# A change to a kernel

A Trainium2 kernel in raw Bass. Each change is traced through the code before it is run; then its result is given, and at the end why.

## The inputs

From the reference program:

~~~python
D_MODEL = 1024
BATCH = 1
SEQ = 256
DEPTH = 2
DEC_BATCH = 8
DEC_SEQ = 4
PAST_LEN = 2048
PAGE_SIZE = 128
GLA_HEADS = 4
GLA_DK = 64
GLA_DV = 128
GLA_RANK = 16
GLA_TAU = 16.0
GLA_CHUNK = 64
GMLP_GROUPS = 4
GMLP_WIDTH = 512
GMLP_CHUNK = 128
CONV_WIDTH = 512
CONV_K = 31
SWA_HEADS = 8
SWA_KV_HEADS = 2
SWA_GROUP = SWA_HEADS // SWA_KV_HEADS
SWA_HEAD_DIM = 64
WINDOW = 128
ROPE_DIM = SWA_HEAD_DIM // 4
ROPE_THETA = 500000.0
N_BRANCH = 4
BRANCH_WIDTH = 512
FFN_HIDDEN = ((8 * D_MODEL // 3 + 255) // 256) * 256
IN_SPLITS = (GLA_HEADS * GLA_DK, GLA_HEADS * GLA_DK, GLA_HEADS * GLA_DV, GLA_HEADS * GLA_DV, GLA_RANK,
             GMLP_WIDTH, GMLP_WIDTH, CONV_WIDTH, CONV_WIDTH,
             SWA_HEADS * SWA_HEAD_DIM, SWA_KV_HEADS * SWA_HEAD_DIM, SWA_KV_HEADS * SWA_HEAD_DIM)
IN_COLS = sum(IN_SPLITS)
NORM_EPS = 1e-6
LN_EPS = 1e-5
kernel_name = "hybrid_gla_gmlp_conv_swa_step"
~~~

The reference program's inputs, by name, type and shape:

~~~text
x_prompt: float32 [1, 256, 1024]
x_sample: float32 [8, 4, 1024]
state_gla: float32 [2, 8, 4, 64, 128]
state_conv: float32 [2, 8, 30, 512]
cache_swa_k: float32 [2, 8, 128, 2, 64]
cache_swa_v: float32 [2, 8, 128, 2, 64]
norm1_g: float32 [2, 1024]
w_in: float32 [2, 1024, 4368]
b_in: float32 [2, 4368]
w_alpha2: float32 [2, 16, 256]
b_alpha: float32 [2, 256]
gla_norm_g: float32 [2, 128]
gmlp_ln_g: float32 [2, 512]
gmlp_ln_b: float32 [2, 512]
w_spatial: float32 [2, 4, 128, 128]
b_spatial: float32 [2, 4, 128]
conv_w: float32 [2, 31, 512]
conv_b: float32 [2, 512]
conv_ln_g: float32 [2, 512]
conv_ln_b: float32 [2, 512]
q_norm_g: float32 [2, 64]
k_norm_g: float32 [2, 64]
sinks: float32 [2, 8]
w_gate: float32 [2, 1024, 4096]
b_gate: float32 [2, 4096]
w_branch: float32 [2, 4, 512, 1024]
w_out: float32 [2, 1024, 1024]
norm2_g: float32 [2, 1024]
w_gate_up: float32 [2, 1024, 5632]
w_down: float32 [2, 2816, 1024]
~~~

## The kernel

This version passes the check below. Parts that the changes do not touch are left out, as marked.

~~~python
import math
from contextlib import ExitStack
import concourse.bass as bass
import numpy as np
from concourse import mybir
DEPTH, D_MODEL, SEQ, DEC_B, DEC_T, PAST = 2, 1024, 256, 8, 4, 2048
WIN, HD, CONV_K, CONV_W = 128, 64, 31, 512
FFN = 2816
IN_COLS = 4368
P = 128
TS = DEC_B * DEC_T
T = SEQ + TS
KC = D_MODEL // P
HC = FFN // P
NSEG = SEQ // 64
# ... lines 16 to 18 left out
C_A, C_G, D_Q, D_K, D_V, A_Q, A_K, A_V, A_R, B_U, B_V = 0, 4, 8, 12, 13, 14, 16, 18, 22, 26, 30
NZ = 34
# ... lines 21 to 25 left out
G0 = Z0 + NZ
# ... lines 27 to 56 left out
for _name, _n in (("eps6", 1), ("eps5", 1), ("heads", TS), ("of_head", P), ("ident", P), ("upper", P), ("band", 2 * P),
                  ("new", 2 * (P + TS)), ("seg", T), ("cos", T), ("sin", T),
                  ("gla", 64), ("gla_s", TS), ("of_b", 4 * DEC_B), ("of_4", 2), ("rep", TS), ("spread", P)):
    CONST_AT[_name] = _cols
    _cols += _n
CONSTS = _cols
# ... lines 63 to 77 stand in the diff
UNSCALED = 5
X_SPLIT = KC - 1
FIRST_CONSTS = CONST_AT["heads"]
# ... lines 81 to 86 stand in the diff
def bank_of(t):
    return t % 2 if t < TB else (t - TB) % 4
def turn_of(t):
    return t // 2 if t < TB else (t - TB) // 4 + (TB // 2 if bank_of(t) < 2 else 0)
def trunk_program(nc, dram):
# ... lines 92 to 94 left out
    with ctx:
# ... lines 96 to 101 left out
        zg = nc.alloc_sbuf_tensor_at("zg", [P, NZ + 4 * KC, T], f32, offset=over_at)
# ... lines 103 to 114 left out
        work = sb("work", [6144])
# ... lines 116 to 121 left out
        w_a2 = sb("w_a2", [2 * P])
# ... lines 123 to 133 left out
        lr = sb("lr", [T])
# ... lines 135 to 137 left out
        ps = ctx.enter_context(nc.psum_tensor("ps", [P, 8, 512], f32))
        def p(name, i=0, n=1):
            at = PARAM_AT[name] + i
            return prm[:, at:at + n]
        def c(name, n=None, i=0):
            at = CONST_AT[name] + i
            return cst[:, at:at + (n or P)]
# ... lines 145 to 147 left out
        sq5 = work[:, 0:5 * T].rearrange("p (c t) -> p c t", t=T)
        r5 = work[:, 5 * T:10 * T].rearrange("p (c t) -> p c t", t=T)
        prob = work[:, 0:3072]
        prob_t = work[:, 3072:6144]
        prob0 = prob[:, 0:1024].rearrange("p (h k) -> p h k", k=P)
        prob1 = prob[:, 1024:3072].rearrange("p (h k) -> p h k", k=2 * P)
        prob0_t = prob_t[:, 0:1024].rearrange("p (h k) -> p h k", k=P)
# ... lines 155 to 167 stand in the diff
        k_tok = work[:, 2816:3328].rearrange("p (a n) -> p a n", a=2)
        k_tok_s = work[:, 3328:3584]
        att_s = work[:, 3584:3712].rearrange("p (h i) -> p h i", h=4)
# ... lines 171 to 173 left out
        old_out = work[:, 2048:2304]
# ... lines 175 to 202 left out
        dve_link, act_link = sem("dve_link"), sem("act_link")
        x_in = [sem(f"x_in{i}") for i in range(4)]
        raw0_in, hi_half, lo_half = sem("raw0_in"), sem("hi_half"), sem("lo_half")
        const_in, prm_in, w_lr_in, small_in, hist_in, kv_in, state_in = (
            sem(n) for n in ("const_in", "prm_in", "w_lr_in", "small_in", "hist_in", "kv_in", "state_in"))
# ... lines 208 to 210 left out
        def E(name):
            if name not in ev:
                ev[name] = sem(name)
            return ev[name]
        def steps_of(place):
            def at(step):
                while place[0] < STEP[step]:
                    yield
# ... lines 219 to 243 left out
        def _(sp):
            def row(name, i):
                return dram[name][i:i + 1].rearrange("a p n -> (a p) n")
            def load(src, g, units):
                slot = g % RING
                if g >= RING:
                    wait_lo(sp, g - RING)
                sp.dma_start(raw[:, slot, 0:units * UNIT], src).then_inc(raw_in[slot], 16)
            def params(l):
                sp.dma_start(prm[:, :], row("params", l)).then_inc(prm_in, 16)
# ... lines 254 to 256 left out
            def small_loads(l, i):
                if i == 0:
                    sp.dma_start(w_lr[:, :, :], row("w_lr", l).rearrange("p (c n) -> p c n", n=32)).then_inc(w_lr_in, 16)
# ... lines 260 to 263 left out
                elif i == 2:
                    sp.dma_start(w_a2[:, :], row("w_a2", l)).then_inc(small_in, 16)
                    sp.dma_start(w_sp[:, :, :], row("w_sp", l).rearrange("p (g t) -> p g t", g=4)).then_inc(small_in, 16)
                    sp.dma_start(b_sp[:, :, :], row("b_sp", l).rearrange("p (g t) -> p g t", g=4)).then_inc(small_in, 16)
                elif i == 3:
                    sp.dma_start(k_hist, row("k_hist", l)).then_inc(kv_in, 16)
                elif i == 4:
                    sp.dma_start(kv[:, 1024:2048], row("v_hist", l)).then_inc(kv_in, 16)
# ... lines 272 to 281 left out
            for l in range(DEPTH):
                g0 = l * BLOCKS
                for b in range(NZ):
# ... lines 285 to 288 left out
                    if b in (24, 30):
                        old, new = ("cache_k", "k_sample") if b == 24 else ("cache_v", "v_sample")
                        sp.dma_start(dram[new][l:l + 1].rearrange("a b t n -> (a b) t n")[:, 0:WIN - DEC_T, :],
                                     dram[old][l:l + 1].rearrange("a b t n -> (a b) t n")[:, DEC_T:WIN, :])\
                            .then_inc(cached, 16)
                def value_rows(q):
                    for j in range(4):
# ... lines 296 to 307 stand in the diff
                    load(row("w_out", l * KC + b), g0 + O0 + b, 8)
                sp.wait_ge(E("gv_done"), 4 * (l + 1))
                sp.dma_start(row("gmlp_v", l).rearrange("p (c t) -> p c t", c=4), z[:, B_V:B_V + 4, SEQ:T]).then_inc(stored, 16)
                sp.wait_ge(E("state_done"), l + 1)
                sp.dma_start(row("gla_prompt", l), state[:, :, :].rearrange("p a v -> p (a v)")).then_inc(stored, 16)
                sp.wait_ge(E("state_s_done"), l + 1)
                sp.dma_start(row("gla_sample", l), kv[:, :]).then_inc(stored, 16)
                sp.wait_ge(E("conv_h"), l + 1)
                sp.dma_start(row("conv_prompt", l).rearrange("p (c t) -> p c t", c=4), hist_p[:, :, SEQ:SEQ + HIST]).then_inc(stored, 16)
                sp.dma_start(row("conv_sample", l), hist_s[:, :, :, :].rearrange("p c b t -> p (c b t)")).then_inc(stored, 16)
                sp.wait_ge(E("qk_done"), l + 1)
                sp.dma_start(row("k_prompt", l), z[:, D_K, WIN:SEQ]).then_inc(stored, 16)
                sp.wait_ge(E("qk_sq"), l + 1)
                sp.dma_start(row("v_prompt", l), z[:, D_V, WIN:SEQ]).then_inc(stored, 16)
# ... lines 322 to 342 left out
        def _(pe):
# ... lines 344 to 363 left out
            def mixers(l, l1):
# ... lines 365 to 376 left out
                for k in range(KC):
                    part = slice(32 * (k % 4), 32 * (k % 4) + 32)
                    mm = pe.matmul(ps[part, 6, 0:T], w_lr[:, k, :], sq[:, k, :], start=k < 4, stop=k >= 4)
                mm.then_inc(E("lr_sums"), 1)
# ... lines 381 to 398 stand in the diff
                pe.transpose(ps[0:TS, 6, 3 * P:4 * P], z[:, D_K, SEQ:T], c("ident")).then_inc(E("tok_turned"), 1)
                for j in range(4):
                    for kvh in range(2):
                        r = slice(64 * kvh, 64 * kvh + 64)
# ... lines 403 to 405 left out
                for half in range(2):
                    if half:
# ... lines 408 to 410 left out
                        for b in range(DEC_B):
                            g = slice(TS * (b % 4), TS * (b % 4) + TS)
                            col = (b // 4) * (P + TS)
                            pe.matmul(ps[g, 6, col:col + P], q_smp[:, b, :], k_hist[:, b * P:(b + 1) * P], start=True, stop=True)
                        for b in range(DEC_B):
                            g = slice(TS * (b % 4), TS * (b % 4) + TS)
                            col = (b // 4) * (P + TS) + P
                            mm = pe.matmul(ps[g, 6, col:col + TS], q_smp[:, b, :], z[:, D_K, SEQ:T], start=True, stop=True)
                        mm.then_inc(E("smp_scores"), 1)
# ... lines 420 to 427 left out
                yield from at("probs_s_turned")
                pe.wait_ge(E("probs_s"), l1)
                for h in range(2):
                    pe.transpose(ps[:, 6, h * P:(h + 1) * P], prob_s[:, h, 0:P], c("ident"))
# ... lines 432 to 444 stand in the diff
                for kvh in range(2):
                    r = slice(64 * kvh, 64 * kvh + 64)
# ... lines 447 to 449 left out
                for b in range(DEC_B):
                    for kvh in range(2):
                        r = slice(64 * kvh, 64 * kvh + 64)
                        at_b = 32 * (b % 4) + 16 * kvh
                        mm = pe.matmul(out[r, b], v_hist[:, b, r],
                                       prob_st[:, b // 4, at_b:at_b + 16].rearrange("p (j t) -> p j t", j=4),
                                       start=False, stop=b == DEC_B - 1, skip_group_check=True)
                mm.then_inc(E("smp_pv"), 1)
# ... lines 458 to 464 stand in the diff
                for turn in range(9):
                    for q in range(4):
                        keys = [(0, k) for k in range(q + 1)] + [(1, k) for k in range(q, q + 5)]
                        if turn >= len(keys):
                            continue
                        rows = slice(TS * q, TS * q + TS)
# ... lines 471 to 481 left out
                mm.then_inc(E("prompt_pv"), 1)
                yield from at("v_turn")
                pe.wait_ge(E("smp_od"), l1)
# ... lines 485 to 488 left out
                pe.wait_ge(E("prompt_od"), l1)
# ... lines 490 to 494 left out
                pe.wait_ge(E("v_copied"), l1)
                pe.wait_ge(E("k_neg_done"), l1)
                for hp in range(2):
                    for ch in range(0, NSEG, 2):
                        for par in range(2):
                            r = slice(64 * par, 64 * par + 64)
                            for odd in range(2):
                                tok = slice((ch + odd) * 64, (ch + odd) * 64 + 64)
                                col = (hp * 2 + ch // 2) * 64
# ... lines 504 to 510 left out
                mm.then_inc(E("att_in"), 1)
                yield from at("k_turn")
                pe.wait_ge(E("k_last_done"), l1)
# ... lines 514 to 524 left out
                pe.wait_ge(E("k_copied"), l1)
                for h in range(4):
                    for a in range(2):
# ... lines 528 to 542 stand in the diff
                    out = ps[:, 2 + ch // 2, :].rearrange("p (h i) -> p h i", h=4)
                    for k in range(2):
                        mm = pe.matmul(out[:, 2 * k:2 * k + 2, 64 * (ch % 2):64 * (ch % 2) + 64], state[:, k, :],
# ... lines 546 to 557 stand in the diff
                yield from at("smp_old")
                pe.wait_ge(state_in, l1 * 16)
                pe.wait_ge(E("q_own_done"), l1)
# ... lines 561 to 566 left out
                mm.then_inc(E("smp_old"), 1)
                yield from at("smp_out")
                pe.wait_ge(E("old_out"), l1)
# ... lines 570 to 575 left out
                mm.then_inc(E("smp_out"), 1)
# ... lines 577 to 599 left out
                for i in range(2):
                    for k in range(2):
                        for j in range(4):
                            r = slice(TS * j, TS * j + TS)
                            for par in range(2):
                                o, at_h = slice(64 * par, 64 * par + 64), k * P + 64 * par
                                h = 2 * k + par
                                col = (2 * i + k) * P
# ... lines 608 to 641 left out
            for l in range(DEPTH):
# ... lines 643 to 678 left out
                for t in range(4 * KC):
                    wait_lo(pe, g0 + G0 + t)
# ... lines 681 to 762 left out
        def _(act):
# ... lines 764 to 766 left out
            def link(ins, l):
                ins.then_inc(act_link, 1)
                chain[0] += 1
                act.wait_ge(act_link, chain[0])
# ... lines 771 to 780 left out
            def drain_gate(l, t):
                wait_block(act, l, G0 + t)
                act.activation(gate[:, t, :], ps[:, t % 2, 0:T], ACT.Identity, bias=p("b_gate", t)).then_inc(bank_free[t % 2], 1)
            def logs():
                act.preload_act_table_set("natural_log_exp_and_others")
            def rstd(l, out, sums, n, eps, event):
                for o, v in zip(out, sums):
                    ins = act.activation(o, v, ACT.Ln, scale=1.0 / n, bias=c(eps, 1)[0:o.shape[0]])
                link(ins, l)
                for o in out:
                    ins = act.activation(o, o, ACT.Exp, scale=-0.5)
                ins.then_inc(E(event), 1)
# ... lines 793 to 797 left out
            def conv_out(l, half):
                act.wait_ge(E("conv_sums"), 2 * l + half + 1)
                if half == 0:
                    act.wait_ge(E("conv_samples"), l + 1)
                    for k in range(4):
                        act.activation(z[:, C_A + k, SEQ:T], z[:, C_A + k, SEQ:T], ACT.Identity, bias=p("conv_b", k))
                for i in range(2):
                    k = 2 * half + i
                    ins = act.activation(z[:, C_A + k, 0:SEQ], ps[:, 7, i * SEQ:(i + 1) * SEQ], ACT.Identity, bias=p("conv_b", k))
                ins.then_inc(E("conv_out"), 1)
            def mixers(l, l1):
# ... lines 809 to 824 left out
                for t in (D_V - 1, D_V):
                    wait_drained(act, l, TZ + t)
                act.activation(sq5, z[:, D_Q:D_Q + 5, :], ACT.Square).then_inc(E("qk_sq"), 1)
# ... lines 828 to 834 stand in the diff
                act.activation(vs[0:TS, :, :].rearrange("p a n -> p (a n)"), ps[0:TS, 6, 2 * P:4 * P], ACT.Copy)\
                    .then_inc(E("tok_copied"), 1)
                for kvh in range(2):
                    r = slice(64 * kvh, 64 * kvh + 64)
# ... lines 839 to 841 left out
                for blk, src, sums in ((0, prob0, "exp0"), (1, prob1, "exp1")):
                    if blk:
# ... lines 844 to 848 left out
                        act.activation(small[:, 2, 16:18], small[:, 2, 16:18], ACT.Exp).then_inc(E("exp_s"), 1)
# ... lines 850 to 856 left out
                    ins = act.activation(small[:, 2, 8 * blk:8 * blk + 8], small[:, 2, 8 * blk:8 * blk + 8], ACT.Exp)
                    ins.then_inc(E(sums), 1)
                yield from at("probs_s_copied")
                act.wait_ge(E("probs_s_turned"), l1)
# ... lines 861 to 870 stand in the diff
                    .then_inc(E("smp_od"), 1)
                act.dma_start(kv[:, :], dram["state"][l:l + 1].rearrange("a p n -> (a p) n")).then_inc(state_in, 16)
                yield from at("prompt_od")
                act.wait_ge(E("prompt_pv"), l1)
                for blk in range(2):
                    ins = act.activation(
# ... lines 877 to 899 stand in the diff
                act.activation(v_heads, ps[:, 3, 2 * P:3 * P], ACT.Copy)
                act.activation(k_tok_s, ps[:, 3, 0:2 * P], ACT.Copy).then_inc(E("k_copied"), 1)
                yield from at("gelu")
                for t in (NZ - 2, NZ - 1):
# ... lines 904 to 907 left out
                act.wait_ge(E("smp_old"), l1)
                act.activation(old_out, ps[:, 6, 0:2 * P], ACT.Copy).then_inc(E("old_out"), 1)
# ... lines 910 to 912 left out
                for a in range(2):
                    act.wait_ge(E("chunk_out"), l * NSEG + 2 * a + 2)
                    act.activation(gla_o[:, :, a * P:(a + 1) * P], ps[:, 2 + a, :].rearrange("p (h i) -> p h i", h=4), ACT.Copy)
                act.wait_ge(E("smp_out"), l1)
# ... lines 917 to 927 left out
                act.activation(gla_rs, gla_rs, ACT.Exp, scale=-0.5).then_inc(E("gla_rstd"), 1)
                act.activation(rs_m[:, :], rs_m[:, :], ACT.Exp, scale=-0.5).then_inc(E("cv_rstd"), 1)
                yield from at("r_silu")
                act.activation(z[:, A_R:A_R + 4, :], z[:, A_R:A_R + 4, :], ACT.Silu).then_inc(E("r_silu"), 1)
                yield from at("c_silu")
                act.wait_ge(E("cv_scaled"), l1)
                for k in range(4):
                    ins = act.activation(z[:, C_A + k, :], z[:, C_A + k, :], ACT.Silu, scale=p("conv_g", k),
                                         bias=p("conv_lb", k))
# ... lines 937 to 952 left out
                for k in range(4):
                    act.wait_ge(E("gm_scaled"), 4 * l + k + 1)
                    act.activation(z[:, B_V + k, :], z[:, B_V + k, :], ACT.Identity, scale=p("gmlp_g", k),
                                   bias=p("gmlp_b", k)).then_inc(E("gv_done"), 1)
# ... lines 957 to 969 left out
            def normed_part(which, k):
                act.activation(x_hi[:, k, :], x[:, k, :], ACT.Copy, scale=p(f"norm{which}", k)).then_inc(xh_done, 1)
            def xn_part(l, k):
# ... lines 973 to 976 left out
                act.activation(x_hi[:, k, :], sq[:, k, :], ACT.Copy, scale=p("norm1", k)).then_inc(xh_done, 1)
# ... lines 978 to 1000 left out
            for l in range(DEPTH):
# ... lines 1002 to 1019 left out
                for t in range(4 * KC):
                    if t == 0:
                        drain_z(l, NZ - 1)
# ... lines 1023 to 1087 left out
        def _(dve):
# ... lines 1089 to 1091 left out
            def link(ins, l):
                ins.then_inc(dve_link, 1)
                chain[0] += 1
                dve.wait_ge(dve_link, chain[0])
# ... lines 1096 to 1101 left out
            def merged_part(l, k):
                dve.wait_ge(xh_done, x_part_at(l, MG + k))
                dve.tensor_tensor(m_lo[:, k, :], gate[:, k, :], m_hi[:, k, :].bitcast(f32), ALU.subtract).then_inc(xl_done, 1)
            def branch_input(l, k, src):
                hi, lo = branch_part(k)
                dve.wait_ge(xh_done, x_part_at(l, BR + k))
                dve.tensor_tensor(lo, src, hi.bitcast(f32), ALU.subtract).then_inc(xl_done, 1)
            def normed_part(count, which, k):
                dve.wait_ge(xh_done, count)
                dve.scalar_tensor_tensor(out=x_lo[:, k, :], in0=x[:, k, :], scalar=p(f"norm{which}", k),
                                         in1=x_hi[:, k, :].bitcast(f32), op0=ALU.mult, op1=ALU.subtract).then_inc(xl_done, 1)
            def parts_of(src, event):
                link(dve.tensor_copy(part_hi, src), 0)
                dve.tensor_tensor(part_lo, src, part_hi.bitcast(f32), ALU.subtract).then_inc(E(event), 1)
# ... lines 1116 to 1125 left out
            def conv(l, l1):
# ... lines 1127 to 1133 left out
                for k in range(4):
                    ins = dve.scalar_tensor_tensor(out=hist_s[:, k, :, HIST:EXT],
# ... lines 1136 to 1154 left out
                before = [0, 0]
                for half in range(2):
                    if half:
# ... lines 1158 to 1163 stand in the diff
                            src = hist_p[:, k, tap:tap + SEQ]
                            acc = ps[:, 7, i * SEQ:(i + 1) * SEQ]
                            w = p("conv_w", k * CONV_K + tap)
                            if tap:
                                dve.wait_ge(dve_link, before[i])
                                ins = dve.scalar_tensor_tensor(out=acc, in0=src, scalar=w, in1=acc, op0=ALU.mult, op1=ALU.add)
# ... lines 1170 to 1185 left out
            def layer_norm(l, l1, tile, mean_bank, squared, name):
# ... lines 1187 to 1190 left out
                dve.scalar_tensor_tensor(out=t4, in0=bcast(ps[:, mean_bank, 0:T], 4), scalar=-1.0 / 512, in1=t4,
                                         op0=ALU.mult, op1=ALU.add).then_inc(E(f"{name}_centred"), 1)
# ... lines 1193 to 1213 left out
            def mixers(l, l1, conv_steps):
                dve.wait_ge(const_in, 16)
                yield
# ... lines 1217 to 1223 stand in the diff
                link(dve.stream_shuffle(r5, z[:, D_Q:D_Q + 5, :], TURN), l)
# ... lines 1225 to 1230 stand in the diff
                                         scalar=HD ** -0.5, in1=bcast(c("band", P, P), 8), op0=ALU.mult, op1=ALU.add)\
                    .then_inc(E("prob0_in"), 1)
                dve.wait_ge(E("prob0_in"), l1)
                link(dve.tensor_reduce(small[:, 0, 0:8], prob0, AX.X, ALU.max), l)
                softmax_in(l, l1, slice(0, 8), "shift0")
                yield
                dve.wait_ge(E("smp_scores"), l1)
# ... lines 1238 to 1243 left out
                for half in range(2):
                    dve.wait_ge(E("scores1"), 2 * l + half + 1)
                    ins = dve.scalar_tensor_tensor(
# ... lines 1247 to 1253 left out
                dve.wait_ge(E("exp0"), l1)
                softmax_out(l, l1, slice(0, 8), prob0, "probs0")
                dve.wait_ge(E("probs0"), l1)
                dve.transpose(prob0_t, prob0).then_inc(E("probs0_turned"), 1)
                yield
                dve.wait_ge(E("exp_s"), l1)
                softmax_out(l, l1, slice(16, 18), prob_s, "probs_s")
                yield
                dve.wait_ge(E("exp1"), l1)
                softmax_out(l, l1, slice(8, 16), prob1, "probs1")
                dve.wait_ge(E("probs1"), l1)
# ... lines 1265 to 1288 stand in the diff
                    dve.scalar_tensor_tensor(out=qz[r, par:4:2, :], in0=z[r, A_Q:A_Q + 2, :], scalar=64 ** -0.5, in1=e_pos[r, :, :],
                                             op0=ALU.mult, op1=ALU.mult)
                dve.wait_ge(E("e_neg_done"), l1)
# ... lines 1292 to 1298 stand in the diff
                for par in range(2):
                    for odd in range(2):
                        r = slice(64 * odd, 64 * odd + 64)
                        for hp in range(2):
                            dve.tensor_tensor(attz[r, 2 * hp + par, :, 64 * odd:64 * odd + 64],
                                              ps[r, 4 + par, hp * P:(hp + 1) * P].rearrange("p (a i) -> p a i", a=2),
                                              c("gla", 64)[r].unsqueeze(1).to_broadcast([64, 2, 64]), ALU.mult)
                    for h in (par, 2 + par):
                        r = slice(TS * h, TS * h + TS)
                        ins = dve.tensor_tensor(att_s[r, h, :], ps[r, 4 + par, 256:256 + TS], c("gla_s", TS)[r], ALU.mult)
                ins.then_inc(E("att_done"), 1)
                dve.wait_ge(E("k_copied"), l1)
# ... lines 1311 to 1313 left out
                link(dve.memset(q_own, 0.0), l)
                for k in range(2):
                    ins = dve.tensor_copy(q_own[:, k, :, 8 * k:8 * k + 8].rearrange("p b (h t) -> p h b t", h=2),
                                          qz[:, 2 * k:2 * k + 2, SEQ:T].rearrange("p h (b t) -> p h b t", t=DEC_T))
# ... lines 1318 to 1324 stand in the diff
                        ins = dve.tensor_copy(state[:, :, :].rearrange("p a v -> p (a v)"), ps[:, 4, 0:2 * P])
                    else:
# ... lines 1327 to 1333 stand in the diff
                    yield
                for _ in conv_steps:
                    pass
                dve.wait_ge(E("conv_out"), 2 * l + 2)
# ... lines 1338 to 1340 left out
                dve.nop().then_inc(E("state_step"), 1)
                dve.wait_ge(E("smp_old"), l1)
                last = e_pos[:, :, SEQ:T].rearrange("p a (b t) -> p b a t", t=DEC_T)[:, :, :, DEC_T - 1:DEC_T]
                for k in range(2):
                    ins = dve.tensor_tensor(s_smp[:, :, k, :], s_smp[:, :, k, :], last[:, :, k, :].to_broadcast([P, DEC_B, P]), ALU.mult)
# ... lines 1346 to 1349 left out
                for h in range(0, 4, 2):
                    ins = dve.scalar_tensor_tensor(out=g_tmp[:, h:h + 2, :], in0=gla_o[:, h:h + 2, :], scalar=p("gla_g"),
# ... lines 1352 to 1355 left out
                dve.tensor_tensor(z[:, A_R:A_R + 4, :], z[:, A_R:A_R + 4, :], g_tmp, ALU.mult).then_inc(E("a_out"), 1)
# ... lines 1357 to 1362 left out
                dve.tensor_tensor(new, new, ps[:, 2:6, :].rearrange("p j (i n) -> p i j n", i=2), ALU.add).then_inc(E("smp_added"), 1)
# ... lines 1364 to 1367 left out
            def gmlp(l, l1):
# ... lines 1369 to 1386 left out
                dve.wait_ge(small_in, l1 * 48)
                for a in range(2):
                    ins = dve.tensor_tensor(g_tmp[:, :, a * P:(a + 1) * P], ps[:, 4 + a, :].rearrange("p (g t) -> p g t", g=4), b_sp[:, :, :], ALU.add)
                for g in range(4):
                    ins = dve.tensor_tensor(g_tmp[:, g, SEQ:T].rearrange("p (b t) -> p b t", t=DEC_T),
# ... lines 1392 to 1417 left out
            for n in (4, 2, 1):
                ins = dve.tensor_tensor(sq[:, 0:n, :], sq[:, 0:n, :], sq[:, n:2 * n, :], ALU.add)
# ... lines 1420 to 1426 left out
            for l in range(DEPTH):
# ... lines 1428 to 1441 left out
                for k in range(KC):
                    dve.wait_ge(xh_done, x_part_at(l, XN + k))
                    dve.scalar_tensor_tensor(out=x_lo[:, k, :], in0=sq[:, k, :], scalar=p("norm1", k),
                                             in1=x_hi[:, k, :].bitcast(f32), op0=ALU.mult, op1=ALU.subtract).then_inc(xl_done, 1)
# ... lines 1446 to 1451 left out
                dve.tensor_scalar(lr[:, :], ps[:, 6, 0:T], p("b_lr"), None, ALU.add).then_inc(E("lr_ready"), 1)
# ... lines 1453 to 1489 left out
                for t in range(KC):
                    wait_block(dve, l, O0 + t)
                    dve.tensor_tensor(x[:, t, :], ps[:, t % 4, 0:T], x[:, t, :], ALU.add).then_inc(bank_free[t % 4], 1)
# ... lines 1493 to 1518 left out
                for t in range(KC):
# ... lines 1520 to 1522 left out
                    dve.tensor_tensor(x[:, t, :], ps[:, t % 4, 0:T], x[:, t, :], ALU.add).then_inc(bank_free[t % 4], 1)
# ... lines 1524 to 1528 left out
        def _(pool):
            def add_squares(n):
                for k in range(1, KC):
# ... lines 1532 to 1534 left out
                    pool.tensor_tensor(sq[:, 0, :], sq[:, 0, :], sq[:, k, :], ALU.add).then_inc(squares, 1)
            pool.wait_ge(raw0_in, 32)
            pool.wait_ge(x_in[3], 16)
            for i in range(KC - X_SPLIT):
# ... lines 1539 to 1543 left out
                pool.tensor_tensor(x_lo[:, k, :], sq[:, k, :], x_hi[:, k, :].bitcast(f32), ALU.subtract).then_inc(E("x_pool"), 1)
# ... lines 1545 to 1576 left out
def constants():
# ... lines 1578 to 1610 left out
    rows, group = np.arange(P) % TS, np.arange(P) // TS
# ... lines 1612 to 1617 left out
def kernel(**inputs):
# ... lines 1619 to 1621 left out
    L = DEPTH
# ... lines 1623 to 1627 left out
    heads = np.arange(8).reshape(2, 4).T.reshape(-1)
# ... lines 1629 to 1654 left out
    w_a2 = np.zeros((L, 4, 32, 2 * P), np.float32)
    w_a2[:, :, 0:16] = a["w_alpha2"][:, None]
    w_a2 = w_a2.reshape(L, P, 2 * P)
# ... lines 1658 to 1703 left out
~~~

## The check

Each version is built for the chip and then run in the instruction-level simulator with its race detector on. The run must end, and the outputs must be finite and agree with the reference within bounds. A version can fail by a data race, a semaphore race, a deadlock, NaN or inf, wrong values, a read of memory that it has not written, or a refusal by the build. The simulator fills memory that was never written with NaN and refuses most reads of bytes that still belong to an earlier tile.

## Change 1, to the kernel above

~~~diff
--- before.py
+++ after.py
@@ -63,15 +63,15 @@
 STEP = dict(
     chunk1=44, chunk2=45, chunk3=46, gla_spread=53, n1_sums=0, n1_rstd=0, n1_sums0=3, n1_rstd0=3, c_gate0=12,
     lr_sums=8, c_gate=8, qk_sq=14, qk_sums=14, qk_rstd=3, qk_turned=15, scores0=25, tok_copied=27, scores1=9,
-    exp0=20, exp1=25, prompt_pv=26, prompt_od=25, smp_scores=27, conv0=35,
-    conv1=48, exp_s=33, probs_s_turned=35, probs_s_copied=32, smp_pv=36, smp_od=36, decay_in=24, decay_log=22,
-    v_copied=40, decay_exp=35, att_in=41, k_copied=43, gelu=46, chunks=43, smp_old=33, old_out=44, smp_out=47,
+    exp0=20, exp1=30, prompt_pv=36, prompt_od=37, smp_scores=27, conv0=40,
+    conv1=48, exp_s=29, probs_s_turned=32, probs_s_copied=33, smp_pv=26, smp_od=36, decay_in=24, decay_y=16, decay_log=17,
+    v_copied=38, decay_exp=35, att_in=39, k_copied=43, gelu=46, chunks=43, smp_old=33, old_out=44, smp_out=47,
     gla_o=37, cv_mean=49, cv_sq=50, smp_update0=57, smp_update1=58, gla_sums=52, gla_rstd=52, cv_var=39, r_silu=54,
     c_silu=56, a_parts=51, gates0=60, gm_mean=60, gm_sq=61, gm_var=63, gv_done=64, gv_turned=65, gv_copied=68,
     mixed=68, gates1=62, gates2=63, gates3=72, gm_add=1, gm_centre=6, gm_add2=0, gm_scale=2, w_bd=3, b_out=68,
     in1=66, in2=66, in3=73, v_turn=37, k_turn=42)
-CONV_RUNS = (8, 1, 0, 2, 5, 2, 0, 2, 4, 1, 12, 3, 4, 3, 1, 4, 6, 5, 2, 4, 9, 10, 8, 9, 10, 7, 3, 8, 2, 0, 3, 5,
-             2, 0, 5, 1, 0, 11, 2, 4, 2, 3, 6, 5, 0, 6, 7, 4, 13, 0, 11, 13, 7, 3)
+CONV_RUNS = (8, 1, 0, 0, 0, 6, 2, 0, 4, 4, 3, 0, 6, 6, 3, 4, 11, 5, 2, 4, 9, 10, 8, 9, 10, 7, 3, 8, 2, 0, 0, 3,
+             5, 2, 0, 5, 4, 3, 0, 2, 6, 3, 4, 8, 0, 6, 7, 4, 13, 0, 11, 13, 7, 3)
 STORES_PER_LAYER = 9
 ORDER = (0, 3, 2, 1)
 FIRST = SLOT // 2
@@ -81,6 +81,7 @@
 WARM_UP = 27
 CONSTS_AT = 6
 GLA_BANKS = (2, 3, 6, 7)
+QUARTER = T // 4
 TURN = [(p + 8) % 16 if p < 16 else p for p in range(32)]
 BRANCH_IN = ((A_R, "a_out"), (D_Q, "prompt_od"), (C_A, "c_out"), (B_U, "b_out"))
 SPLIT_STEPS = {"in1": 1, "in2": 2, "in3": 3}
@@ -155,13 +156,14 @@
         prob1_t = prob_t[:, 1024:3072].rearrange("p (h k) -> p h k", k=2 * P)
         v_rows = zg[:, NZ + 4 * KC - 4:NZ + 4 * KC, :].rearrange("p a t -> p (a t)")[:, 0:1024]\
             .rearrange("p (c n) -> p c n", n=P)
-        decay_y = zg[:, NZ + 3 * KC:NZ + 3 * KC + 2, :]
+        decays = zg[:, NZ + 3 * KC:NZ + 3 * KC + 2, :]
+        to_last = zg[:, NZ + 3 * KC + 2:NZ + 3 * KC + 4, :]
         c_free = zg[:, C_G:C_G + 4, :].rearrange("p a t -> p (a t)")
         prob_s = c_free[:, 0:2 * (P + TS)].rearrange("p (h k) -> p h k", h=2)
         prob_st = c_free[:, 320:320 + 2 * P].rearrange("p (h r) -> p h r", h=2)
         prob_nt = c_free[:, 576:576 + 2 * P].rearrange("p (h r) -> p h r", h=2)
         gl = work[:, 0:2304].rearrange("p (a c t) -> p a c t", a=4, t=T)
-        bcum, e_pos, k_neg, e_last = gl[:, 0], gl[:, 1], gl[:, 2], gl[:, 3]
+        e_pos, k_neg = gl[:, 1], gl[:, 2]
         v_tok = zg[:, C_G:C_G + 4, :].rearrange("p a t -> p (a t)")[:, 0:1024]\
             .rearrange("p (a n) -> p a n", a=2)
         v_tok_s = work[:, 2304:2816]
@@ -296,12 +298,12 @@
                         sp.dma_start(v_rows[TS * q:TS * q + TS].rearrange("p (a j) n -> p a j n", j=4)[:, :, j, :],
                                      vt[TS * j:TS * j + TS, :, :]).then_inc(E("v_rows_in"), 16)
                 for b in range(4 * KC):
-                    load(row("w_gate", l * 4 * KC + b), g0 + G0 + b, 8)
                     if b == 0:
                         sp.wait_ge(E("tok_copied"), l + 1)
                     if b < 2:
                         value_rows(2 * b)
                         value_rows(2 * b + 1)
+                    load(row("w_gate", l * 4 * KC + b), g0 + G0 + b, 8)
                 for b in range(2 * KC):
                     load(row("w_branch", l * 2 * KC + b), g0 + BR0 + b, 8)
                 for b in range(KC):
@@ -381,18 +383,30 @@
                 yield from at("qk_sums")
                 pe.wait_ge(E("qk_sq"), l1)
                 pe.wait_ge(E("lr_ready"), l1)
-                for k in range(5):
-                    r = slice(TS * (k % 4), TS * (k % 4) + TS)
-                    mm = pe.matmul(ps[r, 2 + k // 4, 0:T], c("heads", TS), sq5[:, k, :], start=True, stop=True)
+                for k in range(4):
+                    r = slice(TS * k, TS * k + TS)
+                    pe.matmul(ps[r, 2, 0:T], c("heads", TS), sq5[:, k, :], start=True, stop=True)
+                for q in range(4):
+                    r = slice(TS * q, TS * q + TS)
+                    mm = pe.matmul(ps[r, 3, 0:QUARTER], c("heads", TS), sq5[:, 4, q * QUARTER:(q + 1) * QUARTER],
+                                   start=True, stop=True)
                 mm.then_inc(E("qk_sums"), 1)
                 yield from at("qk_turned")
+                pe.wait_ge(small_in, l1 * 48)
+                for k in range(2):
+                    mm = pe.matmul(ps[:, 6 + k, 0:T], w_a2[:, k * P:(k + 1) * P], lr[:, :], start=True, stop=True)
+                mm.then_inc(E("decay_in"), 1)
                 pe.wait_ge(E("qk_rstd"), l1)
-                for k in range(5):
-                    r = slice(TS * (k % 4), TS * (k % 4) + TS)
-                    mm = pe.matmul(ps[:, 2 + k, 0:T], c("of_head")[r], r5[r, k // 4, :], start=True, stop=True)
+                for k in range(4):
+                    r = slice(TS * k, TS * k + TS)
+                    pe.matmul(ps[:, 2 + k, 0:T], c("of_head")[r], r5[r, 0, :], start=True, stop=True)
+                for q in range(4):
+                    r = slice(TS * q, TS * q + TS)
+                    mm = pe.matmul(ps[:, 2 + q, T:T + QUARTER], c("of_head")[r], r5[r, 1, 0:QUARTER], start=True, stop=True)
                 mm.then_inc(E("qk_sums"), 1)
                 yield from at("scores0")
                 pe.wait_ge(E("qk_done"), l1)
+                pe.wait_ge(E("decay_y"), l1)
                 for k in range(2):
                     pe.transpose(ps[:, 6, k * P:(k + 1) * P], z[:, D_V, k * P:(k + 1) * P], c("ident"))
                 pe.transpose(ps[0:TS, 6, 2 * P:3 * P], z[:, D_V, SEQ:T], c("ident"))
@@ -432,13 +446,6 @@
                 for h in range(2):
                     mm = pe.transpose(ps[0:TS, 6, 2 * P + h * P:3 * P + h * P], prob_s[:, h, P:P + TS], c("ident"))
                 mm.then_inc(E("probs_s_turned"), 1)
-                yield from at("decay_in")
-                pe.wait_ge(E("shift1"), l1)
-                pe.wait_ge(E("lr_ready"), l1)
-                pe.wait_ge(small_in, l1 * 48)
-                for k in range(2):
-                    mm = pe.matmul(ps[:, 2 + k, 0:T], w_a2[:, k * P:(k + 1) * P], lr[:, :], start=True, stop=True)
-                mm.then_inc(E("decay_in"), 1)
                 yield from at("smp_pv")
                 pe.wait_ge(E("probs_s_copied"), l1)
                 out = ps[:, 6, 0:P].rearrange("p (j b t) -> p b j t", j=4, b=DEC_B)
@@ -458,7 +465,6 @@
                 yield from at("prompt_pv")
                 pe.wait_ge(E("probs0_turned"), l1)
                 pe.wait_ge(E("probs1_turned"), l1)
-                pe.wait_ge(E("decay_y"), l1)
                 pe.wait_ge(E("v_rows_in"), l1 * 256)
                 heads0 = prob0_t.rearrange("p (v j) k -> p v j k", v=2)
                 heads1 = prob1_t.rearrange("p (i v u) k -> p v i u k", v=2, u=2)
@@ -528,15 +534,16 @@
                         mm = pe.matmul(ps[:, 2 + a, h * P:(h + 1) * P], v_tok[:, a, h * P:(h + 1) * P], attz[:, h, a, :],
                                        start=h == 0, stop=False, skip_group_check=True)
                 mm.then_inc(E("chunk_out"), 1)
-                def updates(a):
-                    for k in range(2):
-                        for odd in range(2):
-                            rows = slice(64 * odd, 64 * odd + 64)
-                            for par in range(2):
-                                o, at_h = slice(64 * par, 64 * par + 64), k * P + 64 * par
-                                h = 2 * k + par
-                                mm = pe.matmul(ps[o, 4 + odd, k * P:(k + 1) * P], k_tok[rows, a, at_h:at_h + 64],
-                                               v_tok[rows, a, h * P:(h + 1) * P], start=True, stop=True)
+                def updates():
+                    for a in range(2):
+                        for k in range(2):
+                            for odd in range(2):
+                                rows = slice(64 * odd, 64 * odd + 64)
+                                for par in range(2):
+                                    o, at_h = slice(64 * par, 64 * par + 64), k * P + 64 * par
+                                    h, col = 2 * k + par, (2 * a + k) * P
+                                    mm = pe.matmul(ps[o, 4 + odd, col:col + P], k_tok[rows, a, at_h:at_h + 64],
+                                                   v_tok[rows, a, h * P:(h + 1) * P], start=True, stop=True)
                     mm.then_inc(E("update"), 1)
                 def from_state(ch):
                     pe.wait_ge(E("state_step"), l * NSEG + ch)
@@ -546,12 +553,10 @@
                                        qz[:, 2 * k:2 * k + 2, ch * 64:ch * 64 + 64], start=False, stop=True,
                                        skip_group_check=True)
                     mm.then_inc(E("chunk_out"), 1)
-                updates(0)
+                updates()
                 yield from at("chunk1")
                 from_state(1)
                 yield from at("chunk2")
-                pe.wait_ge(E("state_step"), l * NSEG + 2)
-                updates(1)
                 from_state(2)
                 yield from at("chunk3")
                 from_state(3)
@@ -828,7 +833,17 @@
                 yield from at("qk_rstd")
                 logs()
                 act.wait_ge(E("qk_sums"), 2 * l + 1)
-                rstd(l, [r5[:, 0, :], r5[0:TS, 1, :]], [ps[:, 2, 0:T], ps[0:TS, 3, 0:T]], HD, "eps6", "qk_rstd")
+                rstd(l, [r5[:, 0, :], r5[:, 1, 0:QUARTER]], [ps[:, 2, 0:T], ps[:, 3, 0:QUARTER]], HD, "eps6", "qk_rstd")
+                yield from at("decay_y")
+                act.wait_ge(E("decay_in"), l1)
+                for k in range(2):
+                    ins = act.activation(decays[:, k, :], ps[:, 6 + k, 0:T], ACT.Identity, bias=p("b_alpha", k))
+                ins.then_inc(E("decay_y"), 1)
+                yield from at("decay_log")
+                act.wait_ge(E("decay_y"), l1)
+                link(act.activation(to_last, decays, ACT.Abs), l)
+                link(act.activation(to_last, to_last, ACT.Exp, scale=-1.0), l)
+                act.activation(to_last, to_last, ACT.Ln, bias=1.0).then_inc(E("decay_log"), 1)
                 yield from at("tok_copied")
                 act.wait_ge(E("tok_turned"), l1)
                 act.activation(vt[:, :, :].rearrange("p a n -> p (a n)"), ps[:, 6, 0:2 * P], ACT.Copy)
@@ -861,10 +876,14 @@
                 act.activation(c_free[:, 320:576], ps[:, 6, 0:2 * P], ACT.Copy)
                 act.activation(c_free[0:TS, 576:832], ps[0:TS, 6, 2 * P:4 * P], ACT.Copy)\
                     .then_inc(E("probs_s_copied"), 1)
-                act.wait_ge(E("decay_in"), l1)
-                for k in range(2):
-                    ins = act.activation(decay_y[:, k, :], ps[:, 2 + k, 0:T], ACT.Identity, bias=p("b_alpha", k))
-                ins.then_inc(E("decay_y"), 1)
+                yield from at("decay_exp")
+                act.wait_ge(E("decay_sum"), l1)
+                act.wait_ge(E("probs0_turned"), l1)
+                act.wait_ge(E("probs1_turned"), l1)
+                act.activation(e_pos, decays, ACT.Exp, scale=1.0 / 16).then_inc(E("e_pos_done"), 1)
+                act.activation(k_neg, decays, ACT.Exp, scale=-1.0 / 16).then_inc(E("e_neg_done"), 1)
+                act.wait_ge(E("last_diff"), l1)
+                act.activation(to_last, to_last, ACT.Exp, scale=1.0 / 16).then_inc(E("e_last_done"), 1)
                 yield from at("smp_od")
                 act.wait_ge(E("smp_pv"), l1)
                 act.activation(z[:, D_Q:D_Q + 4, SEQ:T], ps[:, 6, 0:P].rearrange("p (j q) -> p j q", j=4), ACT.Copy)\
@@ -877,23 +896,12 @@
                         z[:, D_Q:D_Q + 4, blk * P:(blk + 1) * P].rearrange("p j (q n) -> p q j n", q=4),
                         ps[:, 2:6, blk * P:(blk + 1) * P].rearrange("p q (j n) -> p q j n", j=4), ACT.Copy)
                 ins.then_inc(E("prompt_od"), 1)
-                yield from at("conv0")
-                conv_out(l, 0)
-                yield from at("decay_log")
-                act.wait_ge(E("decay_y"), l1)
-                link(act.activation(e_pos, decay_y, ACT.Abs), l)
-                link(act.activation(e_pos, e_pos, ACT.Exp, scale=-1.0), l)
-                act.activation(e_pos, e_pos, ACT.Ln, bias=1.0).then_inc(E("decay_log"), 1)
                 yield from at("v_copied")
                 act.wait_ge(E("v_turned"), l1)
                 act.activation(v_tok, ps[:, 4:6, :], ACT.Copy)
                 act.activation(v_tok_s, ps[:, 6, :], ACT.Copy).then_inc(E("v_copied"), 1)
-                yield from at("decay_exp")
-                act.wait_ge(E("decay_sum"), l1)
-                act.activation(e_pos, bcum, ACT.Exp, scale=1.0 / 16).then_inc(E("e_pos_done"), 1)
-                act.activation(k_neg, bcum, ACT.Exp, scale=-1.0 / 16).then_inc(E("e_neg_done"), 1)
-                act.wait_ge(E("last_diff"), l1)
-                act.activation(e_last, e_last, ACT.Exp, scale=1.0 / 16).then_inc(E("e_last_done"), 1)
+                yield from at("conv0")
+                conv_out(l, 0)
                 yield from at("k_copied")
                 act.wait_ge(E("k_turned"), l1)
                 act.activation(k_tok, ps[:, 2, :].rearrange("p (a n) -> p a n", a=2), ACT.Copy)
@@ -1158,6 +1166,7 @@
                         dve.wait_ge(E("conv_out"), 2 * l + 1)
                     else:
                         dve.wait_ge(E("n1_rstd"), l1)
+                        dve.wait_ge(E("decay_y"), l1)
                     for tap in range(CONV_K):
                         for i in range(2):
                             k = 2 * half + i
@@ -1217,7 +1226,8 @@
                 dve.wait_ge(E("qk_sums"), 2 * l + 2)
                 dve.scalar_tensor_tensor(out=z[:, D_Q:D_Q + 4, :], in0=z[:, D_Q:D_Q + 4, :], scalar=p("q_g"), in1=ps[:, 2:6, 0:T],
                                          op0=ALU.mult, op1=ALU.mult)
-                dve.scalar_tensor_tensor(out=z[:, D_K, :], in0=z[:, D_K, :], scalar=p("k_g"), in1=ps[:, 6, 0:T],
+                keys = z[:, D_K, :].rearrange("p (q n) -> p q n", q=4)
+                dve.scalar_tensor_tensor(out=keys, in0=keys, scalar=p("k_g"), in1=ps[:, 2:6, T:T + QUARTER],
                                          op0=ALU.mult, op1=ALU.mult).then_inc(E("qk_normed"), 1)
                 yield
                 dve.wait_ge(E("qk_normed"), l1)
@@ -1225,6 +1235,20 @@
                 link(dve.tensor_tensor(r5, r5, bcast(c("sin", T), 5), ALU.mult), l)
                 link(dve.tensor_tensor(z[:, D_Q:D_Q + 5, :], z[:, D_Q:D_Q + 5, :], bcast(c("cos", T), 5), ALU.mult), l)
                 dve.tensor_tensor(z[:, D_Q:D_Q + 5, :], z[:, D_Q:D_Q + 5, :], r5, ALU.add).then_inc(E("qk_done"), 1)
+                yield
+                dve.wait_ge(E("decay_log"), l1)
+                link(dve.scalar_tensor_tensor(out=to_last, in0=decays, scalar=0.0, in1=to_last, op0=ALU.min,
+                                              op1=ALU.subtract), l)
+                for k in range(2):
+                    ins = dve.tensor_tensor_scan(decays[:, k, :], c("seg", T), to_last[:, k, :], 0.0, ALU.mult, ALU.add)
+                ins.then_inc(E("decay_sum"), 1)
+                dve.wait_ge(E("decay_sum"), l1)
+                for k in range(2):
+                    v, w = to_last[:, k, 0:SEQ].rearrange("p (n i) -> p n i", i=64), decays[:, k, 0:SEQ].rearrange("p (n i) -> p n i", i=64)
+                    dve.tensor_tensor(v, w[:, :, 63:64].to_broadcast([P, NSEG, 64]), w, ALU.subtract)
+                    v, w = to_last[:, k, SEQ:T].rearrange("p (n i) -> p n i", i=DEC_T), decays[:, k, SEQ:T].rearrange("p (n i) -> p n i", i=DEC_T)
+                    ins = dve.tensor_tensor(v, w[:, :, DEC_T - 1:DEC_T].to_broadcast([P, DEC_B, DEC_T]), w, ALU.subtract)
+                ins.then_inc(E("last_diff"), 1)
                 yield
                 dve.wait_ge(E("scores0"), l1)
                 dve.scalar_tensor_tensor(out=prob0, in0=ps[:, 2:4, :].rearrange("p a (h k) -> p (a h) k", k=P),
@@ -1265,24 +1289,8 @@
                 dve.transpose(prob1_t, prob1).then_inc(E("probs1_turned"), 1)
                 yield
                 yield
-                for t in (A_R + 2, A_R + 3):
+                for t in (A_K, A_K + 1):
                     wait_drained(dve, l, TZ + t)
-                dve.wait_ge(E("decay_y"), l1)
-                link(dve.tensor_scalar(bcum, decay_y, 0.0, None, ALU.min), l)
-                dve.wait_ge(E("decay_log"), l1)
-                link(dve.tensor_tensor(bcum, bcum, e_pos, ALU.subtract), l)
-                for k in range(2):
-                    ins = dve.tensor_tensor_scan(e_last[:, k, :], c("seg", T), bcum[:, k, :], 0.0, ALU.mult, ALU.add)
-                link(ins, l)
-                dve.tensor_copy(bcum, e_last).then_inc(E("decay_sum"), 1)
-                dve.wait_ge(E("decay_sum"), l1)
-                for k in range(2):
-                    v, w = e_last[:, k, 0:SEQ].rearrange("p (n i) -> p n i", i=64), bcum[:, k, 0:SEQ].rearrange("p (n i) -> p n i", i=64)
-                    dve.tensor_tensor(v, w[:, :, 63:64].to_broadcast([P, NSEG, 64]), w, ALU.subtract)
-                    v, w = e_last[:, k, SEQ:T].rearrange("p (n i) -> p n i", i=DEC_T), bcum[:, k, SEQ:T].rearrange("p (n i) -> p n i", i=DEC_T)
-                    ins = dve.tensor_tensor(v, w[:, :, DEC_T - 1:DEC_T].to_broadcast([P, DEC_B, DEC_T]), w, ALU.subtract)
-                ins.then_inc(E("last_diff"), 1)
-                yield
                 dve.wait_ge(E("e_pos_done"), l1)
                 for par in range(2):
                     r = slice(64 * par, 64 * par + 64)
@@ -1292,7 +1300,7 @@
                 dve.tensor_tensor(k_neg, z[:, A_K:A_K + 2, :], k_neg, ALU.mult).then_inc(E("k_neg_done"), 1)
                 dve.wait_ge(E("e_last_done"), l1)
                 dve.wait_ge(E("k_neg_done"), l1)
-                dve.tensor_tensor(z[:, A_K:A_K + 2, :], z[:, A_K:A_K + 2, :], e_last, ALU.mult).then_inc(E("k_last_done"), 1)
+                dve.tensor_tensor(z[:, A_K:A_K + 2, :], z[:, A_K:A_K + 2, :], to_last, ALU.mult).then_inc(E("k_last_done"), 1)
                 yield
                 link(dve.memset(att_s, 0.0), l)
                 dve.wait_ge(E("att_in"), l1)
@@ -1318,7 +1326,8 @@
                 ins.then_inc(E("q_own_done"), 1)
                 yield
                 for ch in range(NSEG):
-                    dve.wait_ge(E("update"), l * 2 + ch // 2 + 1)
+                    at_ch = 2 * P * (ch // 2)
+                    dve.wait_ge(E("update"), l + 1)
                     if ch >= 1:
                         dve.wait_ge(E("chunk_out"), l * NSEG + ch + 1)
                     if ch == 0:
@@ -1327,7 +1336,8 @@
                         for k in range(2):
                             ins = dve.scalar_tensor_tensor(out=state[:, k, :], in0=state[:, k, :],
                                                            scalar=e_pos[:, k, ch * 64 + 63:ch * 64 + 64],
-                                                           in1=ps[:, 4 + ch % 2, k * P:(k + 1) * P], op0=ALU.mult, op1=ALU.add)
+                                                           in1=ps[:, 4 + ch % 2, at_ch + k * P:at_ch + (k + 1) * P],
+                                                           op0=ALU.mult, op1=ALU.add)
                     ins.then_inc(E("state_done") if ch == NSEG - 1 else E("state_step"), 1)
                     if ch < NSEG - 1:
                         dve.wait_ge(E("state_step"), l * NSEG + ch + 1)
~~~

### Trace

1. Hunks in order.
 - STEP and CONV_RUNS are retimed; `decay_y=16` and `decay_log=17` are new steps; `QUARTER = T // 4` is 72.
 - Views: `decays` is zg blocks NZ+24..25, `to_last` is NZ+26..27, and `bcum` and `e_last` disappear.
 - SP: the gate load moves after the `tok_copied` wait and `value_rows`.
 - PE qk: the key sums go to bank 3 as four quarters, the spread key norm goes to banks 2..5 at columns 288..359, and the decay matmuls move to banks 6 and 7.
 - PE: the old `decay_in` step and the `decay_y` wait before `prompt_pv` go.
 - PE: `updates()` does both chunk pairs at once, in banks 4 and 5.
 - ACT: new `decay_y` and `decay_log`; `decay_exp` is earlier; `conv0` comes after `v_copied`.
 - DVE: conv half 0 waits `decay_y`; the key norm is reshaped; the decay scan is moved; the drained wait is A_K; state reads use `at_ch`.

2. Key sums. Is every row of `r5[:, 1, 0:QUARTER]` written? For q=0..3 the matmul writes `ps[32q:32q+32, 3, 0:72]`, all 128 rows. The Ln reads `ps[:, 3, 0:QUARTER]`, so nothing unwritten is read. Bank 2 gets rows 32k, columns 0:288, one head block per quadrant. Each start clears its own quadrant and nothing accumulates.

3. Spread. Bank 2+k gets columns 0:288 from rows 32k of `r5[.., 0, :]`, and bank 2+q gets 288:360 from rows 32q of `r5[.., 1, 0:72]`. 360 is below 512. Do two row tiles meet in one bank, which the Trainium skill's PSUM page warns about? Bank 2 sees row tile 0 twice, bank 5 row tile 3 twice; never two different ones. The second start clears bits, not data. PE waits `qk_rstd`, after ACT's reads of banks 2 and 3 (linked).
 - DVE reads `ps[:, 2:6, T:T + QUARTER]` as [P,4,72] against `z[:, D_K, :]` split (q n), also [P,4,72]; quarter q matches. There is one PSUM input. It closes.

4. Decay matmuls write banks 6 and 7, columns 0:288. Bank 6 last held the lr sums; DVE's read ends with `lr_ready`, which PE waits for at `qk_sums`. Bank 7: DVE's wait on `n1_rstd` before conv suggests the norm sums live there. Lines 365-376 are left out. `qk_sq` comes from ACT later in its program, and `rstd` links its Ln before going on, so `qk_sq` covers that read if norm1's `rstd` is ACT's earlier call.
 - Next writers: bank 6 by the `scores0` transposes, after `pe.wait_ge(E("decay_y"), l1)`; bank 7 by conv on DVE, after `dve.wait_ge(E("decay_y"), l1)`. Both are closed.
 - `small_in` reaches 48·l1 after three loads in `small_loads(l, 2)`. The place of that call is left out (lines 285-288); whether SP reaches it by PE step 15 cannot be read.

5. Can DVE block on `decay_y` before producing something that ACT or PE needs for it? The chain is `decay_in` <- `lr_ready`, `qk_sq`, `small_in`. `lr_ready` stands at line 1451; the layer code that interleaves conv (1453-1489) follows it. ACT owns `drain_z`, so the D_V drain is not seen to need DVE. `qk_sums` 2l+2 comes from the same PE step. No cycle in the printed lines.

6. `decays` and `to_last`. ACT writes `decays` from PSUM; Abs reads it after `decay_y`, and writes `to_last`. Exp and Ln run in place, linked. DVE waits `decay_log`, computes min(y,0) − ln(1+exp(−|y|)) into `to_last`, links, and scans into `decays`; after `decay_sum` the differences go to `to_last`. ACT reads `decays` after `decay_sum` and `to_last` after `last_diff`. This is the same arithmetic as the old `bcum` and `e_last`.
 - Gate drains 24..27 overwrite these blocks. The last DVE read of `to_last` is `k_last_done`; PE's k_turn waits for it, ACT waits `k_turned` at step 43, and gate block 26 is near step 34+26=60. Closed. Other views of blocks 26 and 27 would be in lines left out.

7. `e_pos` is work 576:1152 and `k_neg` 1152:1728, inside `prob` (0:3072). ACT now waits `probs0_turned` and `probs1_turned` before writing, so DVE has finished reading `prob`. `prob_t` starts at 3072. No overlap.

8. The removed PE waits. The old `decay_in` waited `shift1` before banks 2 and 3 were rewritten. Now `prompt_pv` rewrites 2..5 after `probs1_turned`, which follows the scores read and `exp1` on DVE. The order survives.

9. ACT order versus DVE. `decay_exp` waits only on DVE events that depend on scores and exp1, all earlier on ACT. PE v_turn waits `smp_od` and `prompt_od`, issued after `decay_exp`; DVE reaches `probs1_turned` without v_turn. No cycle.
 - `conv0` now sits between `v_copied` and `k_copied`. DVE's wait on `k_copied` therefore needs conv half 0 issued before it. Formerly half 0 was needed earlier still, before `decay_log`. CONV_RUNS has 54 entries both before and after. The sums are 248 and 244, the second layer's 27 entries dropping from 123 to 119, and `for _ in conv_steps: pass` drains the remainder. How entries map to yields is left out, so half 0's place before `k_copied` is a residual risk; the requirement became looser while the early entries became thinner.
 - Yields: one is removed after the old scan and one added after `qk_done`, so the number is unchanged.

10. SP: could holding gate load 0 behind `tok_copied` deadlock? `tok_copied` is at ACT step 27 and its transposes at PE step 25, inside the 34 z blocks, which need no gate block. `value_rows` issues only DMAs. It closes.

11. `updates()`: `mm.then_inc(E("update"), 1)` stands after all loops, so one increment per layer, and DVE waits `l + 1`. For a=0, k=0 the columns are 0:128; for a=1, k=1, 384:512. DVE at ch=2 reads bank 4 from `at_ch`=256, ch=3 bank 5 from 256; both match `(2 * a + k) * P`, odd choosing the bank. PE finishes all writes before DVE reads, so there is no bank conflict. Matmuls complete in order, so the last increment covers all sixteen.
 - State: `from_state(2)` waits `state_step` 4l+2; DVE at ch=2 waits `chunk_out` 4l+3 before overwriting `state`. Each increment is still issued once.
 - Banks 4 and 5 held attention scores, which DVE reads before `att_done`. The chunk matmul needs `attz` too; its wait is in lines 514-524, left out.

12. Drained wait: DVE multiplies z A_Q (16,17) and A_K (18,19). Waiting for 18 and 19 covers both parities and the earlier blocks drained in order. A_R is used only after `r_silu`, on ACT's own drains.

13. Weighing. No printed line fails. The riskiest new access is the decay matmul into banks 6 and 7, closed by the `decay_y` waits before `scores0` and before conv half 0. Left over are the hidden timing of `small_in` and of the conv runs, either of which would be a deadlock. The forecast is a pass.

Verdict before the run: it passes the check (chance of passing: 73 in 100).

### Result

The version failed with a data race.

~~~text
RaceCondition: Single-core race (core 0)
WRITE(work) without proper synchronization with prior op READ(work) which is PE instruction #1002, but this WRITE is only synchronized with PE instructions through #952.
Prior Instruction I-1907 :  PE Matmult out=[dt.float32@ps_set+263168:[[4096, 64], [1, 128]]] in=[dt.float32@work_set+3584:[[6144, 32], [128, 4], [1, 32]], dt.float32@zg_49_set+17920:[[19008, 32], [1, 64]]] start_tensor_calc=True stop_tensor_calc=True tile_size=(32, 64) tile_position=(0, 64) 
Current Instruction I-12077 : DVE Memset out=[dt.float32@work_set+3584:[[6144, 128], [1, 128]]] mode=Const constant=0  update:S[dve_link]++1
~~~

## Trying a fix

The DVE memset of `att_s`, `work` 3584:3712, races with PE #1002. That matmul reads `work` from 3584 in four strips of 32 columns, 128 apart: the second four heads of `prob0_t` (3072:4096), a `prompt_pv` operand. The memset is ordered only through PE #952. Before the change, `e_pos_done` came after ACT's `prompt_od` step, which waits for `prompt_pv`, so DVE's wait for it covered these reads. The change moved `decay_exp` ahead of `smp_od` and `prompt_od`; its new `probs0_turned` and `probs1_turned` waits protect `prob`, not PE's reads of `prob_t`. The memset needs an order after `prompt_pv`. PE signals `att_in` later in its program, and DVE already waits for it one line below, so the memset belongs behind that wait. ACT's `k_tok_s` write into 3328:3584 follows `k_turned`, already later on PE.

~~~diff
--- before.py
+++ after.py
@@ -1303,6 +1303,6 @@
                 dve.tensor_tensor(z[:, A_K:A_K + 2, :], z[:, A_K:A_K + 2, :], to_last, ALU.mult).then_inc(E("k_last_done"), 1)
                 yield
+                dve.wait_ge(E("att_in"), l1)
                 link(dve.memset(att_s, 0.0), l)
-                dve.wait_ge(E("att_in"), l1)
                 for par in range(2):
                     for odd in range(2):
~~~

`att_in` is signalled after every `prompt_pv` matmul in PE order, so the memset can no longer overtake a read of `prob0_t`. The memset stays linked before the masked writes into `att_s`, and no count changes. PE's `att_in` does not need the memset, so no cycle arises. What remains is a fault hidden behind the first one: conv half 0 not issued before DVE's `k_copied` wait, or another lost order in unprinted lines. A pass is more likely. Chance of passing: 79 in 100.

The patched version passed the check.

The run confirms that an order through `att_in` clears the race, and no second fault appeared; the patched version was not run on a chip. The patch cures the fault and keeps the whole change. The swapped lines also put the memset behind the attention matmuls, a little more order than `prompt_pv` needs. No other printed place needs the same mend.

## Why change 1 failed

The rule, that a write needs an order after earlier reads of the same bytes, is the message's. Before the change that order ran from PE to DVE by way of ACT's own queue. In the patched version it rests on PE's: the Trainium skill's tensor-engine page says matmuls complete in program order.

A chip could be harmed (not run): the architecture page calls unsynchronised access to one memory a real hazard, and zeros could replace probabilities not yet read.

The trace in hindsight. Step 7 stopped short. It tested `e_pos` and `k_neg` against `prob` and ended "`prob_t` starts at 3072. No overlap." That is true of those two buffers, but the check stopped at the buffers ACT writes. No step visited `att_s` or its memset; step 11 looked at PSUM banks, the event counts, `state` and `attz`.

Step 9 treated the new ACT order, with `decay_exp` ahead of `prompt_od`, as a question of cycles and not of lost ordering. Step 8 examined removed PE waits for banks 2 to 5, not the SBUF order that ACT had carried to DVE. Step 13's "No printed line fails" is therefore false: the memset of `att_s` is a printed line, and it fails.

Four smaller slips did not decide the result. Step 12 gives A_Q as 16,17 and A_K as 18,19, but the constants put A_Q at 14,15 and A_K at 16,17, so the wait is for 16 and 17. Step 1 calls `decay_log=17` a new step, but it was 22 before and was only retimed. Step 5 places `lr_ready` at line 1451, but that line is left out and `lr_ready` stands at 1452. Step 9 says that `decay_exp` waits only on DVE events that depend on scores and exp1, but it also waits for `decay_sum` and `last_diff`, which come from the scan behind `decay_log`; `decay_log` is earlier on ACT too, so no cycle follows.

Listing what `act.wait_ge(E("prompt_pv"), l1)` protected through ACT's queue would have led to the memset, which in the failing version stands between `k_last_done` and the `att_in` wait.

To carry over. When a block that signals another engine moves ahead of a wait on its own queue, list which orders that wait passed on through the signal, and check that each later access on the receiving engine to bytes (in PSUM, to a bank and 32-partition quadrant) that the waited-for instructions read or wrote still has an order by some path; two engines' reads of the same SBUF bytes need none.
